# A change to a kernel

A Trainium2 kernel in Tile. Each change is traced through the code before it is run; then its result is given, and at the end why.

## The inputs

From the reference program:

~~~python
D_MODEL = 1024
BATCH = 1
SEQ = 1024
DEPTH = 2
HEAD_DIM = 64
N_HEADS = 4
GROUP_W = N_HEADS * HEAD_DIM
N_GROUPS = 4
D_MIX = N_GROUPS * GROUP_W
ROPE_THETA = 10000.0
ATT_BLOCK = 128
NEG = -1e30
LN_EPS = 1e-5
A_KV_HEADS = 2
A_WINDOW = 128
B_CONV = 4
B_CHUNK = 128
B_FBIAS_LO = 3.0
B_FBIAS_HI = 6.0
C_CHUNK = 64
C_EPS = 1e-6
CMP_LEN = 32
CMP_STRIDE = 16
SLC_LEN = 64
N_SEL = 8
NSA_WINDOW = 512
SLC_QBLOCK = 32
FORCE_SCORE = 1e6
DN_ALPHA = (2.0 * DEPTH) ** 0.25
DN_BETA = (8.0 * DEPTH) ** -0.25
SPLITS = (
    ('a_q', GROUP_W), ('a_k', A_KV_HEADS * HEAD_DIM), ('a_v', A_KV_HEADS * HEAD_DIM), ('a_z', GROUP_W),
    ('b_qk', 2 * GROUP_W), ('b_v', GROUP_W), ('b_if', 2 * N_HEADS), ('b_o', GROUP_W), ('b_z', GROUP_W),
    ('c_q', GROUP_W), ('c_f', GROUP_W), ('c_i', GROUP_W), ('c_z', GROUP_W),
    ('d_q', GROUP_W), ('d_kv', 6 * HEAD_DIM), ('d_g', 3 * N_HEADS), ('d_z', GROUP_W),
)
N_COLS = sum(size for _, size in SPLITS)
def setup_inputs(seed: int = 0) -> dict:
    key = jax.random.key(seed)
    ks = jax.random.split(key, 17)
    f32 = jnp.float32
    nrm = lambda k, shape, s: s * jax.random.normal(k, shape, f32)
    x = jax.random.normal(ks[0], (BATCH, SEQ, D_MODEL), f32)
    ln0_g = 1.0 + nrm(ks[1], (D_MODEL,), 0.02)
    ln0_b = nrm(ks[2], (D_MODEL,), 0.02)
    w_in = nrm(ks[3], (DEPTH, D_MODEL, N_COLS), D_MODEL ** -0.5)
    off_f = _col_offset('b_if') + N_HEADS
    b_in = nrm(ks[4], (DEPTH, N_COLS), 0.02)
    b_in = b_in.at[:, off_f:off_f + N_HEADS].add(jnp.linspace(B_FBIAS_LO, B_FBIAS_HI, N_HEADS, dtype=f32))
    a_sinks = nrm(ks[5], (DEPTH, N_HEADS), 0.5)
    b_conv_w = nrm(ks[6], (DEPTH, B_CONV, 2 * GROUP_W), B_CONV ** -0.5)
    b_conv_b = nrm(ks[7], (DEPTH, 2 * GROUP_W), 0.02)
    c_lb = nrm(ks[8], (DEPTH, GROUP_W), 0.5)
    c_norm_g = 1.0 + nrm(ks[9], (DEPTH, GROUP_W), 0.02)
    d_cmp_pe = nrm(ks[10], (DEPTH, 2, CMP_LEN, HEAD_DIM), 0.02)
    d_cmp_w1 = nrm(ks[11], (DEPTH, 2, CMP_LEN * HEAD_DIM, HEAD_DIM), (CMP_LEN * HEAD_DIM) ** -0.5)
    d_cmp_w2 = nrm(ks[12], (DEPTH, 2, HEAD_DIM, HEAD_DIM), HEAD_DIM ** -0.5)
    w_out = nrm(ks[13], (DEPTH, D_MIX, D_MODEL), DN_BETA * D_MIX ** -0.5)
    ln_g = 1.0 + nrm(ks[14], (DEPTH, D_MODEL), 0.02)
    ln_b = nrm(ks[15], (DEPTH, D_MODEL), 0.02)
    return {'x': x, 'ln0_g': ln0_g, 'ln0_b': ln0_b, 'w_in': w_in, 'b_in': b_in, 'a_sinks': a_sinks,
            'b_conv_w': b_conv_w, 'b_conv_b': b_conv_b, 'c_lb': c_lb, 'c_norm_g': c_norm_g,
            'd_cmp_pe': d_cmp_pe, 'd_cmp_w1': d_cmp_w1, 'd_cmp_w2': d_cmp_w2, 'w_out': w_out,
            'ln_g': ln_g, 'ln_b': ln_b}
def setup_inputs(seed=0):
    import zlib
    import numpy as np
    out = dict(_drawn_inputs(seed))
    spreads = {}
    factors = {'a_sinks': 8.0,
     'b_conv_b': 8.0,
     'c_lb': 6.222,
     'c_norm_g': 8.0,
     'd_cmp_pe': 8.0,
     'd_cmp_w1': 3.998}
    for name, (base, spread) in spreads.items():
        noise = np.random.default_rng([zlib.crc32(name.encode()), seed]).standard_normal(out[name].shape)
        drawn = base * np.exp(spread * noise) if base else spread * noise
        out[name] = jnp.asarray(drawn.astype(out[name].dtype))
    for name, factor in factors.items():
        out[name] = (out[name] * factor).astype(out[name].dtype)
    return out
~~~

## The kernel

This version passes the check below. Parts that the changes do not touch are left out, as marked.

~~~python
import math
from contextlib import ExitStack, nullcontext
import numpy as np
import concourse.bass as bass
import concourse.tile as tile
from concourse import mybir
from concourse._compat import with_exitstack
F32 = mybir.dt.float32
F32R = mybir.dt.float32r
BF16 = mybir.dt.bfloat16
I8 = mybir.dt.int8
AF = mybir.ActivationFunctionType
OP = mybir.AluOpType
AX = mybir.AxisListType
PSUM = bass.MemoryType.PSUM
T, D, DEPTH = 1024, 1024, 2
NT = T // 128
TH = T // 2
NTH = NT // 2
WB, AB, PB, PTB, PER_TILE = 6, 2, 6, 3, 1
SCALE_ORDER, SCALE_ACT = (1, 0, 3, 2), (1, 3)
HD, NH = 64, 4
HORD = (0, 2, 1, 3)
NEG = -1e30
LN_EPS = 1e-5
C_EPS = 1e-6
ALPHA = (2.0 * DEPTH) ** 0.25
BIG = 2.0 ** 63
ROPE_THETA = 10000.0
N_CMP = 63
LEVELS = [1, 2, 4, 8, 16, 32, 64]
OFF = {}
# ... lines 33 to 38 left out
N_COLS = _o
def _r(name, a=0, n=None):
    return list(range(OFF[name] + a, OFF[name] + a + n))
def _perm(base):
    return [base + 64 * (2 * g + r) + d for r in range(2) for g in range(2) for d in range(64)]
_kv = OFF['d_kv']
CHUNKS = {
# ... lines 46 to 62 left out
CH_OFF = {}
# ... lines 64 to 68 left out
COL_ORDER = [c for v in CHUNKS.values() for c in v]
FEAT = ['dx', 'dz', 'cz', 'cf', 'cq', 'az', 'bz', 'bo', 'bq', 'bk']
FB = {}
# ... lines 72 to 75 left out
N_FB = _o
Y_ROWS = _perm(0) + list(range(256, 768)) + _perm(768)
# ... lines 78 to 90 left out
    def tab(pos):
        ang = pos.astype(np.float32)[..., None] * inv
        cs, sn = np.cos(ang).astype(np.float32), np.sin(ang).astype(np.float32)
        return cs, sn
# ... lines 95 to 112 left out
    sel = np.zeros((128, 2, 4, 128), np.float32)
# ... lines 114 to 124 left out
def bc(ap, n, axis):
    dims = [list(x) for x in ap.ap]
    dims.insert(1 + axis, [0, n])
    return bass.AP(tensor=ap.tensor, offset=ap.offset, ap=dims)
def raw(ap, off, dims):
    return bass.AP(tensor=ap.tensor, offset=ap.offset + off, ap=[list(ap.ap[0])] + [list(d) for d in dims])
@with_exitstack
def tile_hybrid(ctx, tc, I, out, dbg=None, depth=DEPTH):
    nc = tc.nc
    V, S, G, PE, SY = nc.vector, nc.scalar, nc.gpsimd, nc.tensor, nc.sync
    def f(ap):
        return ap.bitcast(F32)
    const = ctx.enter_context(tc.tile_pool(name="const", bufs=1))
    fix = ctx.enter_context(tc.tile_pool(name="fix", bufs=1))
    wp = ctx.enter_context(tc.tile_pool(name="wp", bufs=2))
    sm = ctx.enter_context(tc.tile_pool(name="sm", bufs=1))
    mp = ctx.enter_context(tc.tile_pool(name="mp", bufs=1))
    pj = ctx.enter_context(tc.tile_pool(name="pj", bufs=2, space=PSUM))
    psS = ctx.enter_context(tc.tile_pool(name="psS", bufs=3, space=PSUM))
    psT = ctx.enter_context(tc.tile_pool(name="psT", bufs=2, space=PSUM))
    dram = ctx.enter_context(tc.tile_pool(name="dram", bufs=2, space=bass.MemoryType.DRAM))
    psO = ctx.enter_context(tc.tile_pool(name="psO", bufs=1, space=PSUM))
    def cload(name, shape, q=SY):
        t_ = const.tile(shape, F32, name=name + "_sb")
        q.dma_start(t_, I[name])
        return t_
    def row_bc(src):
        return bass.AP(tensor=src.tensor, offset=src.offset, ap=[[0, 128], [1, src.shape[-1]]])
    acc = fix.tile([128, NTH, D], F32, tag="acc", name="acc")
    SY.dma_start(acc[:, 0, :], I['x'][0:128, :])
    ident = cload('ident', [128, 128])
    S.preload_act_table_set("natural_log_exp_and_others")
    def norm(x_t, gb, spread=False, dst=None, halves=False):
        st = sm.tile([128, 2, 6], F32, tag="st", name="st", bufs=2)
        for j in range(2):
            V.bn_stats(out=st[:, j, :], in_=x_t[:, j * 512:(j + 1) * 512])
        mv = sm.tile([128, 2], F32, tag="mv", name="mv", bufs=2)
        V.bn_aggr(out=mv, in_=st)
        ve = sm.tile([128, 4], F32, tag="ve", name="ve", bufs=2)
# ... lines 164 to 168 left out
        if not spread:
            for c_ in cuts:
                mid = V.scalar_tensor_tensor(x_t[:, c_], x_t[:, c_], mv[:, 0:1], gb[0][:, c_], op0=OP.subtract, op1=OP.mult)
        with tc.issue_after(mid.ins) if halves else nullcontext():
            V.tensor_tensor(ve[:, 1:2], ve[:, 2:3], ve[:, 2:3], op=OP.mult)
        V.tensor_tensor(ve[:, 1:2], ve[:, 1:2], ve[:, 0:1], op=OP.mult)
# ... lines 175 to 182 left out
        for j, c_ in enumerate(cuts):
            end = V.scalar_tensor_tensor(x_t[:, c_], x_t[:, c_], ve[:, 3:4], gb[1][:, c_], op0=OP.mult, op1=OP.add)
            if dst is not None:
                (SY if j else S).dma_start(dst[:, c_], x_t[:, c_])
        return end
    def load_gb(g, b, tag=None):
        if tag is not None:
            gb2 = mp.tile([128, 2, D], F32, tag=tag, name="gb2")
            gb = [gb2[:, 0, :], gb2[:, 1, :]]
        else:
            gb = [mp.tile([128, D], F32, tag="P", name="gb", bufs=PB) for _ in range(2)]
        SY.dma_start(gb[0], row_bc(g))
        SY.dma_start(gb[1], row_bc(b))
        return gb
    gb0 = load_gb(I['ln0_g'], I['ln0_b'])
    raw0 = [wp.tile([128, 552], F32, tag="wraw", name="w_raw", bufs=2)[:, :512] for _ in range(2)]
    raw2 = mp.tile([128, 2, 512], F32, tag="P", name="w_raw2", bufs=PB)
    first_raw, splits = raw0 + [raw2[:, 0, :], raw2[:, 1, :]], {}
    for j in range(4):
        o_ = 8 * CH_OFF['dq'] + j * 512
# ... lines 203 to 209 left out
    masks = const.tile([128, 3, 128], F32R, name="masks_r")
    cmask = const.tile([128, NT, 64], F32R, name="cmask_r")
    identr = const.tile([128, 128], F32R, name="ident_r")
    rowok = const.tile([128, 1], F32, name="rowok_sb")
    rope_e = const.tile([32, 2, 64], F32, name="rope_e_sb")
    impk = const.tile([128, NTH, 2, 16], F32, name="impk_sb")
    lvm = const.tile([128, 7, 64], I8, name="lvm_i8")
    sel = const.tile([128, 1024], F32R, name="sel_sb")
    rowsel = const.tile([128, 8], F32, name="rowsel_sb")
    ones = const.tile([128, 128], F32, name="ones")
    G.memset(ones, 1.0)
    c_eps = const.tile([128, 1], F32, name="c_eps")
    G.memset(c_eps, C_EPS)
    ones2 = const.tile([128, 128], F32, name="ones2")
# ... lines 224 to 226 left out
    def load_consts():
        G.tensor_copy(identr, ident)
        for name, dst in (('masks', masks), ('cmask', cmask), ('lvm', lvm), ('sel', sel)):
            d2 = dst.rearrange("p a b -> p (a b)") if len(dst.shape) == 3 else dst
            n = d2.shape[1]
            m_ = mp.tile([128, 1024], F32, tag="P", name="m_", bufs=PB)
            SY.dma_start(m_[:, :n], I[name] if len(I[name].shape) == 2 else I[name].rearrange("p a b -> p (a b)"))
            G.tensor_copy(d2, m_[:, :n])
        for name, dst in (('rowok', rowok), ('rope_e', rope_e), ('impk', impk), ('rowsel', rowsel)):
            SY.dma_start(dst, I[name])
    hT = {}
    def to_feature(h_t, t):
        for j in range(2):
            ps = pj.tile([128, 512], F32, tag="pj", name="ps_t")
            for i in range(4):
                PE.transpose(ps[:, i * 128:(i + 1) * 128], h_t[:, (4 * j + i) * 128:(4 * j + i + 1) * 128], ident)
            hi = hT['hi'][:, 4 * j:4 * j + 4, t * 128:(t + 1) * 128]
            lo = hT['lo'][:, 4 * j:4 * j + 4, t * 128:(t + 1) * 128]
            p3 = ps.rearrange("p (a b) -> p a b", a=4)
            S.copy(out=hi, in_=p3)
            V.tensor_tensor(lo, p3, f(hi), op=OP.subtract)
    def load_piece(src, n, nk=2, w=None, raw_=None):
        if w is None:
            w = wp.tile([128, 2, 552], F32R, tag="W", name="w_split", bufs=WB)
        hi, lo = w[:, 0, :nk * n], w[:, 1, :nk * n]
        if raw_ is None:
            raw_ = wp.tile([128, 552], F32, tag="wraw", name="w_raw", bufs=2)[:, :nk * n]
            SY.dma_start(raw_, src)
        S.copy(out=hi, in_=raw_)
        splits['last'] = G.tensor_tensor(lo, raw_, f(hi), op=OP.subtract)
        if nk == 1:
            return hi, lo
        return hi.rearrange("p (k n) -> p k n", k=nk), lo.rearrange("p (k n) -> p k n", k=nk)
    def load_in(l, ch):
        n = len(CHUNKS[ch])
        o = 8 * CH_OFF[ch]
        return [load_piece(I['w_in'][l, :, o + 2 * q_ * n:o + 2 * (q_ + 1) * n], n,
                           raw_=first_raw.pop(0) if first_raw else None) for q_ in range(4)]
    def proj_tok(l, ch, evac, before=None):
        n = len(CHUNKS[ch])
        W = load_in(l, ch)
        bias = wp.tile([128, 276], F32, tag="bias", name="bias", bufs=1)
        SY.dma_start(bias[:, :n], row_bc(I['b_row'][l, CH_OFF[ch]:CH_OFF[ch] + n]))
        for t in range(NTH):
            if before is not None:
                before(t)
            ps = pj.tile([128, 512], F32, tag="pj", name="ps_p")
            for k in range(8):
                a = hT['hi'][:, k, t * 128:(t + 1) * 128]
                b = hT['lo'][:, k, t * 128:(t + 1) * 128]
                hi, lo = W[k // 2][0][:, k % 2, :], W[k // 2][1][:, k % 2, :]
                PE.matmul(ps[:, :n], a, hi, start=(k == 0), stop=False)
                PE.matmul(ps[:, :n], a, lo, start=False, stop=False)
                PE.matmul(ps[:, :n], b, hi, start=False, stop=(k == 7))
            evac(t, ps[:, :n], bias)
    def proj_feat(l, ch, evac):
        n = len(CHUNKS[ch])
        W = load_in(l, ch)
        for m in range(n // 128):
            ps = pj.tile([128, 512], F32, tag="pj", name="ps_f")
# ... lines 287 to 295 left out
    def sigmoid_to(e, src, nb):
        S.activation(out=e, in_=src, func=AF.Exp, scale=-1.0, bias=nb)
        V.tensor_scalar(e, e, BIG, None, op0=OP.min)
        S.activation(out=e, in_=e, func=AF.Ln, bias=1.0)
        S.activation(out=e, in_=e, func=AF.Exp, scale=-1.0)
    def rope(dst, src, H, ctab, stab, P=128, twice=False):
        t1 = sm.tile([128, 4, 64], F32, tag="rp1", name="rp1")[:P, :H]
        t2 = sm.tile([128, 4, 64], F32, tag="rp2", name="rp2")[:P, :H]
        G.tensor_tensor(t1.rearrange("p h (z d) -> p (h z) d", z=2), src.rearrange("p h (z d) -> p (h z) d", z=2),
                        bc(ctab, 2 * H, 0), op=OP.mult)
        sb = bc(stab, H, 0)
        G.tensor_tensor(t2[:, :, 0:32], src[:, :, 32:64], sb, op=OP.mult)
        G.tensor_tensor(t2[:, :, 32:64], src[:, :, 0:32], sb, op=OP.mult)
        if twice:
            t1, t2 = bc(t1, 2, 1), bc(t2, 2, 1)
        G.tensor_tensor(dst[..., 0:32], t1[..., 0:32], t2[..., 0:32], op=OP.subtract)
        G.tensor_tensor(dst[..., 32:64], t1[..., 32:64], t2[..., 32:64], op=OP.add)
    def stack_k(src, dst, P, w, extra=None):
        H = src.shape[1]
        ps = psT.tile([64, 4, 128], F32, tag="T", name="ps_k")
        for h in range(H):
            PE.transpose(ps[:, h, :P], src[:, h, :], ident[:P, :P])
        S.copy(out=dst[0:64], in_=ps[:, :H, :w])
        if extra is not None:
            S.copy(out=extra, in_=ps[:, 0, :w])
        V.tensor_tensor(dst[64:128], ps[:, :H, :w], f(dst[0:64]), op=OP.subtract)
    def stack_q(q_t):
        ps = psT.tile([128, 512], F32, tag="T", name="ps_q")
        for h in range(NH):
            PE.transpose(ps[:, h * 128:(h + 1) * 128], q_t[:, 128 * h:128 * h + 128], ident)
        A1 = mp.tile([128, 4, 128], F32R, tag="A1", name="A1", bufs=AB)
        A2 = mp.tile([128, 4, 128], F32R, tag="A2", name="A2", bufs=AB)
        a1 = A1.rearrange("p a b -> p (a b)")
        S.activation(out=a1, in_=ps, func=AF.Copy, scale=HD ** -0.5)
        V.scalar_tensor_tensor(A2.rearrange("p a b -> p (a b)"), ps, HD ** -0.5, f(a1), op0=OP.mult, op1=OP.subtract)
        return A1, A2
    def scores(i, k0, A1, A2, kcols, Kblk, weigh, win, sink=None, A3=None):
# ... lines 333 to 336 left out
        stt = sm.tile([128, 4, 2, 4], F32, tag="stt", name="stt", bufs=3)
        P = []
        for c, (a, b) in enumerate(cuts):
# ... lines 340 to 342 left out
            Pc = [mp.tile([128, 2, 512], F32, tag="P", name="P", bufs=PB) for _ in range(2)]
            P.append(Pc)
            for h0 in range(0, NH, hb):
                Sp = psS.tile([128, 512], F32, tag="S", name="S_ps")[:, :hb * n].rearrange("p (h k) -> p h k", h=hb)
# ... lines 347 to 396 left out
    def values(sc, Vt, O, first, last):
        k0, cuts, P = sc
        nk = cuts[-1][1] // 128
        for c, (a, b) in enumerate(cuts):
            for kb in range(a // 128, b // 128):
                ps = psT.tile([128, 4, 128], F32, tag="T", name="ps_pt")
                for h in range(NH):
                    PE.transpose(ps[:, h, :], P[c][h // 2][:, h % 2, kb * 128 - a:kb * 128 - a + 128], ident)
                PT = mp.tile([128, 4, 128], F32, tag="PT", name="PT", bufs=PTB)
                if kb % 2:
# ... lines 407 to 409 left out
                for g in range(2):
                    PE.matmul(O[64 * g:64 * g + 64, :], Vt(k0 + kb, g),
                              PT[:, 2 * g:2 * g + 2, :].rearrange("p a b -> p (a b)"),
                              start=(first and kb == 0), stop=(last and kb == nk - 1))
    lay, hd, later = {}, {}, []
    def groups(stage):
        l, hf = stage // 2, stage % 2
        T0 = NTH * hf
        if hf == 0:
            fb = sm.tile([128, 2, N_FB], F32, tag="fb", name="fb", bufs=2)
# ... lines 420 to 423 left out
        gi = sm.tile([128, NTH, 20], F32, tag="gi", name="gi")
        def pb(ch, m):
            j = FB[ch] + m
            return fb[:, 0, j:j + 1], fb[:, 1, j:j + 1]
        def new_y():
            return mp.tile([128, 2, 2, TH], F32R, tag="Y", name="Y")
        def y_split(Y, t, yf):
            y3 = yf.rearrange("p (a b) -> p a b", a=2)
            hi = Y[:, 0, :, t * 128:(t + 1) * 128]
            S.copy(out=hi, in_=y3)
            G.tensor_tensor(Y[:, 1, :, t * 128:(t + 1) * 128], y3, f(hi), op=OP.subtract)
        last = stage == 2 * depth - 1
        def load_out(grp, keep=(None,) * 4):
            return [load_piece(I['w_out'][l, grp, j], 512, 1, keep[j]) for j in range(4)]
        def out_proj(grp, Y, first, W=None, tiles=range(NTH), more=None):
            W = W or load_out(grp)
            for t in tiles:
                for c2 in range(2):
                    ps = pj.tile([128, 512], F32, tag="pj", name="ps_o")
                    terms = [(W, Y, t * 128)] + ([more + (0,)] if more else [])
                    for z, (W_, Y_, y0) in enumerate(terms):
                        for k in range(2):
                            hi, lo = W_[2 * c2 + k]
                            a = Y_[:, 0, k, y0:y0 + 128]
                            b = Y_[:, 1, k, y0:y0 + 128]
                            PE.matmul(ps, a, hi, start=(z == 0 and k == 0), stop=False)
                            PE.matmul(ps, a, lo, start=False, stop=False)
                            PE.matmul(ps, b, hi, start=False, stop=(k == 1 and z == len(terms) - 1))
                    a_ = acc[:, t, c2 * 512:(c2 + 1) * 512]
                    if first:
# ... lines 454 to 456 left out
            if dbg is not None and l == 0:
                yb = mp.tile([128, 2, TH], F32, tag="P", name="dbg_y", bufs=PB)
                V.tensor_tensor(yb, f(Y[:, 0]), f(Y[:, 1]), op=OP.add)
                SY.dma_start(dbg[hf, :, 2 * grp:2 * grp + 2, :], yb)
        def proj_silu(ch, Z, scale=None):
            def ev(m, ps):
                b, nb = pb(ch, m)
                z = Z[:, m, :]
                sigmoid_to(z, ps, nb)
                if scale is not None:
                    V.tensor_scalar(z, z, scale(m), None, op0=OP.mult)
                V.scalar_tensor_tensor(z, ps, b, z, op0=OP.add, op1=OP.mult)
            proj_feat(l, ch, ev)
        def new_z(nm):
            return mp.tile([128, 2, TH], F32, tag="Z", name=nm, bufs=2)
        def ev_q(dst):
            def ev(t, ps, bias):
                qt = sm.tile([128, 4, 64], F32, tag="qt", name="qt")
                V.tensor_tensor(qt, ps.rearrange("p (h d) -> p h d", h=4), bias[:, :256].rearrange("p (h d) -> p h d", h=4),
                                op=OP.add)
                rope(dst[:, t, :].rearrange("p (h z d) -> p h z d", h=4, z=2), qt, 4, cos[:, T0 + t, :], sin[:, T0 + t, :],
                     twice=True)
            return ev
        def ev_kv(dst, Vt, extra=None, rest=None, T1=T0):
            def ev(t, ps, bias):
                kt = sm.tile([128, 2, 64], F32, tag="qt", name="kt")
                V.tensor_tensor(kt.rearrange("p a b -> p (a b)"), ps[:, 0:128], bias[:, 0:128], op=OP.add)
                V.tensor_tensor(Vt[:, T1 + t].rearrange("p a b -> p (a b)"), ps[:, 128:256], bias[:, 128:256], op=OP.add)
                if rest is not None:
                    V.tensor_tensor(rest[:, t, :], ps[:, 256:276], bias[:, 256:276], op=OP.add)
                kr = sm.tile([128, 2, 64], F32, tag="kr", name="kr")
                rope(kr, kt, 2, cos[:, T0 + t, :], sin[:, T0 + t, :])
                c_ = slice((T1 + t) * 128, (T1 + t + 1) * 128)
                stack_k(kr, dst[:, 0:2, c_], 128, 128, extra=None if extra is None else extra[0:64, c_])
            return ev
        def group_D():
            hT['hi'] = fix.tile([128, 8, TH], F32R, tag="hThi", name="hT_hi")
            hT['lo'] = fix.tile([128, 8, TH], F32R, tag="hTlo", name="hT_lo")
            def bring(t):
                if stage == 0:
                    h_t = acc[:, t, :]
                    with (tc.issue_after(lay['n0'].ins) if t else nullcontext()):
                        lay['n0'] = norm(h_t, gb0, halves=True)
                else:
                    h_t = mp.tile([128, D], F32, tag="P", name="h_t", bufs=PB)
                    SY.dma_start(h_t, hd[hf][t])
                to_feature(h_t, t)
            if hf == 0:
                lay['Vd'] = mp.tile([128, NT, 2, 64], F32, tag="Vd", name="Vd")
                lay['KD'] = mp.tile([128, 3, T], F32R, tag="KD", name="KD")
                lay['vc'] = sm.tile([128, 128], F32, tag="vc", name="vc")
                G.memset(lay['vc'], 0.0)
                lay['Kc'] = sm.tile([128, 1, 64], F32R, tag="Kc", name="Kc")
                lay['xtail'] = sm.tile([128, 16], F32, tag="xtail", name="xtail")
            def block_rows():
                for j in range(2):
                    oh = mp.tile([16, 512], F32, tag="P", name="oh", bufs=PB)
                    SY.dma_start(oh, I['onehot'][:, 512 * j:512 * j + 512])
                    G.tensor_copy(lay['KD'][64:80, 2, 512 * j:512 * j + 512], oh)
            Vd, KD, vc, Kc, xtail = (lay[k] for k in ('Vd', 'KD', 'vc', 'Kc', 'xtail'))
            qd = mp.tile([128, NTH, 512], F32, tag="q", name="qd")
            proj_tok(l, 'dq', ev_q(qd), bring)
            if stage == 0:
                with tc.issue_after(splits['last'].ins):
                    load_consts()
            if hf == 0:
                with tc.issue_after(splits['last'].ins):
                    block_rows()
            yield
            XT = mp.tile([128, 2, 544], F32, tag="ca", name="XT")
            SY.dma_start(XT[:, :, 528:544], I['pe'][l])
            kv_rows = (slice(0, 64), slice(64, 128))
            if hf == 1:
                for z, rows in enumerate(kv_rows):
                    G.tensor_copy(XT[rows, z, 0:16], xtail[rows])
            def ev_dx(m, ps):
                b, nb = pb('dx', 0)
                for z, rows in enumerate(kv_rows):
                    S.activation(out=XT[rows, z, 16:528], in_=ps[rows], func=AF.Identity, bias=b[rows])
                    if hf == 0:
                        G.tensor_copy(xtail[rows], XT[rows, z, 512:528])
                V.tensor_copy(XT[64:128, 0, 0:528], XT[0:64, 0, 16:544])
                S.copy(out=XT[0:64, 1, 0:528], in_=XT[64:128, 1, 16:544])
            proj_feat(l, 'dx', ev_dx)
            yield
            w1 = [mp.tile([128, 16, 64], F32, tag="P", name="w1", bufs=PB) for _ in range(2)]
            for z in range(2):
                SY.dma_start(w1[z], I['w1'][l, :, z])
            w2 = sm.tile([128, 64], F32, tag="w2", name="w2")
            SY.dma_start(w2, I['w2'][l])
            nb_, x0, pc = (31, 16, 32) if hf == 0 else (32, 0, 33)
            Hps = psO.tile([128, 256], F32, tag="O", name="Hps")
            for j in range(16):
# ... lines 550 to 552 left out
            hb = sm.tile([128, 1], F32, tag="hb", name="hb")
            V.tensor_copy(hb, Hps[:, pc:pc + 1])
            hx = sm.tile([128, 32], F32, tag="hx", name="hx")
            V.tensor_scalar(hx, Hps[:, 0:32], hb[:, 0:1], None, op0=OP.add)
            hs = sm.tile([128, 32], F32, tag="hs", name="hs")
            sigmoid_to(hs, hx, 0.0)
            V.tensor_tensor(hx, hx, hs, op=OP.mult)
            c_ps = [psS.tile([32, 64], F32, tag="S", name="c_ps") for _ in range(2)]
            for z in range(2):
                PE.matmul(c_ps[z][0:nb_, :], hx[64 * z:64 * z + 64, 0:nb_], w2[64 * z:64 * z + 64, :], start=True, stop=True)
            for g in range(2):
                V.tensor_copy(vc[64 * g + 32 * hf:64 * g + 32 * hf + nb_, 64 * g:64 * g + 64], c_ps[1][0:nb_, :])
            kc = sm.tile([32, 2, 64], F32, tag="Ad", name="kc")
            G.memset(kc, 0.0)
            V.tensor_copy(kc[0:nb_, 0, :], c_ps[0][0:nb_, :])
            rope(kc[:, 1:2, :], kc[:, 0:1, :], 1, rope_e[:, hf, 0:32], rope_e[:, hf, 32:64], P=32)
            stack_k(kc[:, 1:2, :], Kc[:, :, 32 * hf:32 * hf + 32], 32, 32)
            proj_tok(l, 'dkv', ev_kv(KD, Vd, KD[:, 2, :], gi))
            gs = sm.tile([128, NTH, NH, 3], F32, tag="gs", name="gs")
# ... lines 572 to 575 left out
            gc = sm.tile([128, NTH, 2, 2], F32, tag="gc", name="gc")
# ... lines 577 to 579 left out
            Y = new_y()
            nc_ = 32 * (hf + 1)
            yield 'mix'
            def front(t):
# ... lines 584 to 586 left out
                if hf == 1:
                    A3 = mp.tile([80, 4, 128], F32R, tag="A3", name="A3", bufs=AB)
                    G.tensor_copy(A3[0:64], f(A2[0:64]))
                Sc = psS.tile([128, 512], F32, tag="S", name="Sc")
                Sc3 = Sc[:, :4 * nc_].rearrange("p (h n) -> p h n", h=4)
                PE.matmul(Sc3, identr, bc(cmask[:, i, :nc_], 4, 0), start=True, stop=False)
                for z, h in enumerate(HORD):
                    PE.matmul(Sc3[:, z, :], A1[:, h, :], Kc[:, 0, :nc_], start=False, stop=False)
                    PE.matmul(Sc3[:, z, :], A2[:, h, :], Kc[:, 0, :nc_], start=False, stop=(z == NH - 1))
                cs = sm.tile([128, 4, 4], F32, tag="cs", name="cs")
                V.tensor_reduce(out=cs[:, 0, :], in_=Sc3, axis=AX.X, op=OP.max)
                Pc = sm.tile([128, 4, 64], F32, tag="Ad", name="Pc")
                if hf == 0:
                    G.memset(Pc[:, :, 32:64], 0.0)
                P3 = Pc[:, :, :nc_]
                V.tensor_tensor(P3, Sc3, cs[:, 0, :].unsqueeze(2).to_broadcast([128, 4, nc_]), op=OP.subtract)
                S.activation(out=P3, in_=P3, func=AF.Exp)
                V.tensor_reduce(out=cs[:, 1, :], in_=P3, axis=AX.X, op=OP.add)
# ... lines 605 to 609 left out
                if hf == 1:
                    pn = sm.tile([128, 65], F32, tag="pn", name="pn")
# ... lines 612 to 615 left out
                    im = sm.tile([128, 4, 16], F32, tag="im", name="im")
# ... lines 617 to 629 left out
            def middle(t, fr):
                A1, A2, A3, Pc, im, win = fr
                if hf == 1:
                    mt = psT.tile([128, 128], F32, tag="T", name="mt")
                    PE.transpose(mt[0:16, :], im[:, 3, :], ident)
                    V.tensor_copy(A3[64:80], bc(mt[0:16, :], 4, 0))
                slc = scores(T0 + t, 0, A1, A2, lambda h, a, b: KD[:, 0, a:b], KD[0:80, 2, :] if hf else None,
                             gs[:, t, :, 1], 0, A3=A3)
                pcT = psT.tile([128, 2, 128], F32, tag="T", name="pcT")
                for r in range(2):
                    PE.transpose(pcT[:, r, :], Pc[:, 2 * r:2 * r + 2, :].rearrange("p a b -> p (a b)"), ident)
                PcT = mp.tile([128, 4, 128], F32, tag="PT", name="PcT", bufs=PTB)[:, 0:2, :]
                S.copy(out=PcT, in_=pcT)
                O = psO.tile([128, 256], F32, tag="O", name="O")
# ... lines 644 to 650 left out
            for t in range(NTH):
# ... lines 652 to 658 left out
                yf = sm.tile([128, 256], F32, tag="yf", name="yf", bufs=2)
                gated = V.tensor_tensor(yf.rearrange("p (a b) -> p a b", a=2), O.rearrange("p (a b) -> p a b", a=2),
                                        Zd[:, :, t * 128:(t + 1) * 128], op=OP.mult)
                y_split(Y, t, yf)
                with tc.issue_after(gated.ins):
                    for t_ in ((0, 1), (2, 3), (), ())[t]:
                        if later_[t_:]:
# ... lines 666 to 668 left out
        def group_C():
            Vc = mp.tile([128, NTH, 256], F32, tag="Vrec", name="Vc")
            proj_tok(l, 'ci', lambda t, ps, bias: V.tensor_tensor(Vc[:, t, :], ps, bias[:, :256], op=OP.add))
            yield
            if hf == 0:
                cg = sm.tile([128, 2], F32, tag="cg", name="cg")
                SY.dma_start(cg, I['cng'][l])
                lb = sm.tile([128, 2, 8], F32, tag="lb", name="lb")
# ... lines 677 to 679 left out
                else:
                    SY.dma_start(lb[:, :, 0:2], I['clb'])
                    V.tensor_reduce(out=lb[:, :, 2:3], in_=lb[:, :, 0:2], axis=AX.X, op=OP.max)
                    V.tensor_tensor(lb[:, :, 0:2], lb[:, :, 0:2], lb[:, :, 2:3].to_broadcast([128, 2, 2]), op=OP.subtract)
                    S.activation(out=lb[:, :, 0:2], in_=lb[:, :, 0:2], func=AF.Exp)
                    V.tensor_reduce(out=lb[:, :, 2:3], in_=lb[:, :, 0:2], axis=AX.X, op=OP.add)
                    V.reciprocal(lb[:, :, 3:4], lb[:, :, 2:3])
                    V.tensor_tensor(lb[:, :, 0:2], lb[:, :, 0:2], lb[:, :, 3:4].to_broadcast([128, 2, 2]), op=OP.mult)
                    V.tensor_tensor(lb[:, :, 4:5], lb[:, :, 0:1], lb[:, :, 1:2], op=OP.add)
                    V.tensor_tensor(lb[:, :, 6:7], lb[:, :, 4:5], lb[:, :, 0:1], op=OP.subtract)
                    V.tensor_scalar(lb[:, :, 7:8], lb[:, :, 6:7], -1.0, 1.0, op0=OP.mult, op1=OP.add)
                lay['cg'], lay['lb'] = cg, lb
                lay['St'] = sm.tile([128, 2, 64], F32, tag="St", name="St")
            cg, lb, St = lay['cg'], lay['lb'], lay['St']
            KQ = mp.tile([128, 2, NTH, 2, 128], F32, tag="KQ", name="KQ")
            ca = mp.tile([128, NTH, 2, 128], F32, tag="ca", name="ca")
            def ev_cf(m, ps):
                b, nb = pb('cf', m)
                s = ca[:, :, m, :]
                sigmoid_to(s, ps.rearrange("p (c t) -> p c t", c=4), nb)
                V.tensor_scalar(s, s, lb[:, m, 7:8], lb[:, m, 6:7], op0=OP.mult, op1=OP.add)
                V.tensor_scalar(KQ[:, 0, :, m, :], s, -1.0, 1.0, op0=OP.mult, op1=OP.add)
                V.tensor_scalar(s, s, 1.0 / BIG, None, op0=OP.max)
                S.activation(out=s, in_=s, func=AF.Ln)
# ... lines 704 to 708 left out
            def ev_cq(m, ps):
                b, nb = pb('cq', m)
                s, p3 = KQ[:, 1, :, m, :], ps.rearrange("p (c t) -> p c t", c=4)
                sigmoid_to(s, p3, nb)
                V.scalar_tensor_tensor(s, p3, b, s, op0=OP.add, op1=OP.mult)
# ... lines 714 to 718 left out
            Y = new_y()
            yield 'mix'
            def front(c):
                a2 = ca[:, c].rearrange("p m t -> p (m t)")
                E = [mp.tile([128, 4, 256], F32, tag="P", name="E", bufs=PB) for _ in range(2)]
# ... lines 724 to 735 left out
                qe = sm.tile([128, 256], F32, tag="qe", name="qe", bufs=2)
                S.activation(out=qe, in_=a2, func=AF.Exp)
                dec = sm.tile([128, 2], F32, tag="dec", name="dec", bufs=3)
# ... lines 739 to 748 left out
                Ad = sm.tile([128, 2, 2, 64], F32, tag="Ad", name="Ad")
                for part in range(2):
                    SAB = [psS.tile([128, 4, 2, 64], F32, tag="S", name="S_ab") for _ in range(2)]
# ... lines 752 to 775 left out
                Af = mp.tile([128, 2, 2, 128], F32, tag="A1", name="Af", bufs=AB)
# ... lines 777 to 784 left out
            for c in range(NTH):
# ... lines 786 to 789 left out
                if i < NT - 1:
                    kt_ps = psT.tile([128, 256], F32, tag="T", name="kt_ps")
                    for ct in range(2):
                        PE.transpose(kt_ps[:, ct * 128:(ct + 1) * 128], E[1][:, 3, ct * 128:(ct + 1) * 128], ident)
                    kh = sm.tile([128, 4, 64], F32, tag="kh", name="kh")
                    S.copy(out=kh.rearrange("p a b -> p (a b)"), in_=kt_ps)
                O = psO.tile([128, 256], F32, tag="O", name="Oc")
# ... lines 797 to 807 left out
                if i < NT - 1:
                    s_ps = psT.tile([128, 2, 64], F32, tag="T", name="s_ps")
# ... lines 810 to 820 left out
                sq = sm.tile([128, 256], F32, tag="sq", name="sq")
                S.activation(out=sq, in_=O, func=AF.Square)
                ms = psT.tile([128, 256], F32, tag="T", name="ms")
# ... lines 824 to 827 left out
                yf = sm.tile([128, 256], F32, tag="yf", name="yfc", bufs=2)
# ... lines 829 to 833 left out
        def group_A():
            if hf == 0:
                lay['Va'] = mp.tile([128, NTH + 1, 2, 64], F32, tag="Va", name="Va")
                lay['KA'] = mp.tile([128, 2, TH + 128], F32R, tag="KA", name="KA")
                lay['sk'] = sm.tile([128, 2, NH], F32, tag="sk", name="sk")
# ... lines 839 to 846 left out
            qa = mp.tile([128, NTH, 512], F32, tag="q", name="qa")
# ... lines 848 to 852 left out
            Y = new_y()
            yield 'mix'
            def front(t):
                i = T0 + t
                A1, A2 = stack_q(qa[:, t, :])
                k0 = max(0, i - 1)
                return scores(i, k0, A1, A2,
                              lambda h, a, b: KA[:, h // 2, 128 * (k0 - T0 + 1) + a:128 * (k0 - T0 + 1) + b], None,
                              None, 128, sink=sk)
            fr = front(0)
            yield 'front'
            for t in range(NTH):
# ... lines 865 to 867 left out
                O = psO.tile([128, 256], F32, tag="O", name="Oa")
                values(sc, lambda kb, g: Va[:, kb - T0 + 1, g, :], O, True, True)
                yf = sm.tile([128, 256], F32, tag="yf", name="yfa", bufs=2)
# ... lines 871 to 880 left out
        def group_B():
            Vb = mp.tile([128, NTH, NH, 65], F32, tag="Vrec", name="Vb")
            G.memset(Vb[:, :, :, 64:65], 1.0)
            def ev_bv(t, ps, bias):
                V.tensor_tensor(Vb[:, t, :, 0:64], ps.rearrange("p (h d) -> p h d", h=4),
                                bias[:, :256].rearrange("p (h d) -> p h d", h=4), op=OP.add)
            proj_tok(l, 'bv', ev_bv)
            yield
            QK = mp.tile([128, 4, TH], F32, tag="KQ", name="QK")
            if hf == 0:
                lay['cw'] = sm.tile([128, 4, 5], F32, tag="cw", name="cw")
                SY.dma_start(lay['cw'], I['convw'][l])
                lay['ct'] = sm.tile([128, 4, 3], F32, tag="ctail", name="ctail")
                G.memset(lay['ct'], 0.0)
                lay['Cs'] = sm.tile([128, 2, 2, 65], F32, tag="Cs", name="Cs")
                G.memset(lay['Cs'], 0.0)
                lay['m'] = sm.tile([128, 1], F32, tag="mcar", name="mcar")
            cw, ctail, Cs, mcar = lay['cw'], lay['ct'], lay['Cs'], lay['m']
            def ev_conv(base):
                def ev(m, ps):
                    j = base + m
                    b, nb = pb('bq' if base == 0 else 'bk', m)
                    if m == 0:
                        lay['xc'] = mp.tile([128, 2, 3 + TH], F32, tag="ca", name="xc")
# ... lines 905 to 917 left out
            def gate_z():
                Zb = new_z("Zb")
                proj_silu('bz', Zb)
                return Zb
            def gate_o(Zb):
                sb = mp.tile([128, 2, TH], F32, tag="ca", name="sb")
                def ev_bo(m, ps):
                    b, nb = pb('bo', m)
                    s = sb[:, m, :]
                    sigmoid_to(s, ps, nb)
                    G.tensor_tensor(Zb[:, m, :], Zb[:, m, :], s, op=OP.mult)
                proj_feat(l, 'bo', ev_bo)
# ... lines 930 to 933 left out
            lf = mp.tile([128, 4, 128], F32, tag="PT", name="lf", bufs=PTB)
# ... lines 935 to 944 left out
            r_ps = psT.tile([128, 2, 128], F32, tag="T", name="r_ps")
            for z in range(2):
                PE.transpose(r_ps[:, z, :], lf[:, z, :], ident)
            R = mp.tile([128, 4, 128], F32, tag="A2", name="R", bufs=AB)
            rB, rU, rM, rE = (R[:, z, :] for z in range(4))
            rk = sm.tile([128, 4], F32, tag="rk", name="rk")
            rk2 = sm.tile([128, 2, 128], F32, tag="hb4", name="rk2")
            RH = sm.tile([128, 128], F32R, tag="RH", name="RH")
# ... lines 953 to 966 left out
            RB = mp.tile([128, 6, 128], F32R, tag="RB", name="RB")
# ... lines 968 to 974 left out
            u_ps = psT.tile([128, 2, 128], F32, tag="T", name="u_ps")
            PE.transpose(u_ps[:, 0, :], rU, ident)
            PE.transpose(u_ps[:, 1, :], rB, ident)
            uc = sm.tile([128, 2, 4, 4], F32, tag="uc", name="uc")
# ... lines 979 to 986 left out
            Y = new_y() if not last else None
            yield 'mix'
            def front(c):
                i = T0 + c
                cs_ = slice(c * 128, (c + 1) * 128)
                SW = [psS.tile([128, 512], F32, tag="S", name="SW") for _ in range(2)]
# ... lines 993 to 1002 left out
                W = mp.tile([128, 4, 128], F32, tag="A1", name="Wb", bufs=AB)
# ... lines 1004 to 1006 left out
                wl = sm.tile([128, 2, 4], F32, tag="wl", name="wl", bufs=3)
                G.tensor_copy(wl[:, 0, :], W[:, :, 127])
                PTb = mp.tile([128, 4, 128], F32, tag="PT", name="PTb", bufs=PTB)
# ... lines 1010 to 1013 left out
                xb = psT.tile([128, 2, 128], F32, tag="T", name="xb")
                PE.matmul(xb, sel[:, 512 + c * 128:512 + (c + 1) * 128], RB[:, 4:6, :], start=True, stop=True)
                WE = sm.tile([128, 2, 128], F32, tag="sq", name="WE")
                S.activation(out=WE, in_=xb, func=AF.Exp)
                G.tensor_copy(wl[:, 1, 0:2], WE[:, :, 127])
                if i > 0:
                    qw = sm.tile([128, 2, 128], F32, tag="qe", name="qw", bufs=2)
                    G.tensor_tensor(qw, QK[:, 0:2, cs_], WE, op=OP.mult)
                return PTb, qw, wl
            if l < depth - 1:
                hd[hf] = dram.tile([NTH, 128, D], F32, tag=f"hs{hf}", name=f"hs{hf}")
            def finish(t, gb):
                dst = out[(T0 + t) * 128:(T0 + t + 1) * 128, :] if l == depth - 1 else hd[hf][t]
                if T0 + t == NT - 1 and l == depth - 1:
                    norm(acc[:, t, :], gb, dst=dst)
                else:
                    norm(acc[:, t, :], gb, spread=True)
                    SY.dma_start(dst, acc[:, t, :])
            def mixed(c, fr, hb):
                i = T0 + c
                PTb, qw, wl = fr
                ND = psO.tile([128, NH, 65], F32, tag="O", name="ND")
# ... lines 1036 to 1040 left out
                dn = sm.tile([128, 2, NH], F32, tag="dn", name="dn", bufs=2)
# ... lines 1042 to 1046 left out
            def gated(c, hb, Zb):
                h_ps = psT.tile([128, 2, 128], F32, tag="T", name="h_ps")
                for p in range(2):
                    PE.transpose(h_ps[:, p, :], hb[:, 2 * p:2 * p + 2, :].rearrange("p a b -> p (a b)"), ident)
                if Zb is None:
                    Zb = gate_z()
                    gate_o(Zb)
                yf = sm.tile([128, 256], F32, tag="yf", name="yfb", bufs=2)
                V.tensor_tensor(yf.rearrange("p (a b) -> p a b", a=2), h_ps, Zb[:, :, c * 128:(c + 1) * 128], op=OP.mult)
                return Zb, yf
            def state(c, wl):
# ... lines 1058 to 1060 left out
                kt_ps = psT.tile([128, 256], F32, tag="T", name="ktb_ps")
                for p in range(2):
                    PE.transpose(kt_ps[:, p * 128:(p + 1) * 128], QK[:, 2 + p, c * 128:(c + 1) * 128], ident)
                kw = sm.tile([128, 4, 64], F32, tag="kh", name="kw")
                V.tensor_tensor(kw, kt_ps.rearrange("p (h d) -> p h d", h=4),
                                wl[:, 0, :].unsqueeze(2).to_broadcast([128, 4, 64]), op=OP.mult)
                s_ps = psT.tile([128, 2, 2, 65], F32, tag="T", name="sb_ps")
# ... lines 1068 to 1079 left out
            if last:
                hbs = mp.tile([128, NTH, NH, 64], F32, tag="P", name="hbs", bufs=PB)
# ... lines 1082 to 1088 left out
            if last:
                gb = load_gb(I['ln_g'][l], I['ln_b'][l])
                k3 = mp.tile([128, 3, 2, 512], F32R, tag="KD", name="wo_k")
                k1 = mp.tile([128, 2, 512], F32R, tag="Vd", name="wo_v")
                WA, WB_ = load_out(0), load_out(1, [k3[:, 0], k3[:, 1], k3[:, 2], k1])
                for c in range(NTH):
                    YB = mp.tile([128, 2, 2, 128], F32R, tag="P", name="YB", bufs=PB)
# ... lines 1096 to 1102 left out
            for c in range(NTH):
# ... lines 1104 to 1106 left out
                hb = sm.tile([128, NH, 64], F32, tag="hb4", name="hb4")
# ... lines 1108 to 1112 left out
            if not last:
                out_proj(1, Y, False)
                def norm_later(t):
                    if t == 0:
                        gn = mp.tile([128, D], F32, tag="gn", name="gn")
                        bn = mp.tile([128, D], F32, tag="Z", name="bn", bufs=2)
                        SY.dma_start(gn, row_bc(I['ln_g'][l]))
                        SY.dma_start(bn, row_bc(I['ln_b'][l]))
                        lay['gb'] = [gn, bn]
                    finish(t, lay['gb'])
                    SY.dma_start(acc[:, t, :], hd[1 - hf][t])
                later.extend([norm_later] * NTH)
        return [group_D(), group_C(), group_A(), group_B()]
    def norm_ahead(t):
        if t == 0:
            lay['gb'] = load_gb(I['ln0_g'], I['ln0_b'])
            hd[1] = dram.tile([NTH, 128, D], F32, tag="hs1", name="hd1")
        h_t = mp.tile([128, D], F32, tag="P", name="h_a", bufs=PB)
        SY.dma_start(h_t, I['x'][(NTH + t) * 128:(NTH + t + 1) * 128, :])
        norm(h_t, lay['gb'], spread=True)
        SY.dma_start(hd[1][t], h_t)
    def projections(g_, n):
        for _ in range(n):
            if next(g_) == 'mix':
                return True
        return False
# ... lines 1139 to 1153 left out
def prep(inputs):
    g = {k: np.asarray(v) for k, v in inputs.items()}
    L = g['w_in'].shape[0]
# ... lines 1157 to 1169 left out
    a['cng'] = np.ascontiguousarray(g['c_norm_g'].reshape(L, 2, 128).transpose(0, 2, 1))
    def pairs(v):
        lo, hi = v[:, :, :16], v[:, :, 16:]
        kv = [np.concatenate([lo[:, 0], hi[:, 0]], 2), np.concatenate([hi[:, 1], lo[:, 1]], 2)]
        return np.ascontiguousarray(np.stack(kv, 1).swapaxes(2, 3).swapaxes(1, 2))
# ... lines 1175 to 1179 left out
def build(arrays, depth=DEPTH, debug=False):
    import concourse.bacc as _bacc
    nc = _bacc.Bacc("TRN2", target_bir_lowering=False, num_devices=1, dynamic_dma_scratch_size=1024)
    I = {k: nc.dram_tensor(f"in_{k}", v.shape, mybir.dt.from_np(v.dtype), kind="ExternalInput").ap()
         for k, v in arrays.items()}
    out = nc.dram_tensor("out_0", [T, D], F32, kind="ExternalOutput").ap()
    dbg = nc.dram_tensor("dbg", [2, 128, 8, TH], F32, kind="ExternalOutput").ap() if debug else None
    with tile.TileContext(nc, schedule_with_timeline_sim=True) as tc:
        tile_hybrid(tc, I, out, dbg=dbg, depth=depth)
    return nc
def kernel(**inputs):
    from concourse.bass_utils import run_bass_kernel_spmd as _run
    arrays = prep(inputs)
    nc = build(arrays)
    r = _run(nc, [{f"in_{k}": v for k, v in arrays.items()}], core_ids=[0])
    return np.asarray(r.results[0]["out_0"]).reshape(1, T, D)
~~~

## The check

Each version is built for the chip and then run in the instruction-level simulator with its race detector on. The run must end, and the outputs must be finite and agree with the reference within bounds. A version can fail by a data race, a semaphore race, a deadlock, NaN or inf, wrong values, a read of memory that it has not written, or a refusal by the build. The simulator fills memory that was never written with NaN and refuses most reads of bytes that still belong to an earlier tile. Tile gives a tile its slot at its first write; tiles of one tag take their slots in the order in which the code first writes them, while other ready work may be reordered; a deadlock over slots is found when the kernel is built.

## Change 1, to the kernel above

~~~diff
--- before.py
+++ after.py
@@ -224,14 +224,17 @@
     G.memset(ones2, 0.0)
     for j in range(2):
         G.memset(ones2[64 * j:64 * j + 64, 64 * j:64 * j + 64], 1.0)
-    def load_consts():
-        G.tensor_copy(identr, ident)
-        for name, dst in (('masks', masks), ('cmask', cmask), ('lvm', lvm), ('sel', sel)):
+    def cast_consts(pairs):
+        for name, dst in pairs:
             d2 = dst.rearrange("p a b -> p (a b)") if len(dst.shape) == 3 else dst
             n = d2.shape[1]
             m_ = mp.tile([128, 1024], F32, tag="P", name="m_", bufs=PB)
             SY.dma_start(m_[:, :n], I[name] if len(I[name].shape) == 2 else I[name].rearrange("p a b -> p (a b)"))
             G.tensor_copy(d2, m_[:, :n])
+    def load_consts():
+        G.tensor_copy(identr, ident)
+        cast_consts((('masks', masks), ('cmask', cmask)))
+    def load_small():
         for name, dst in (('rowok', rowok), ('rope_e', rope_e), ('impk', impk), ('rowsel', rowsel)):
             SY.dma_start(dst, I[name])
     hT = {}
@@ -431,7 +434,7 @@
             y3 = yf.rearrange("p (a b) -> p a b", a=2)
             hi = Y[:, 0, :, t * 128:(t + 1) * 128]
             S.copy(out=hi, in_=y3)
-            G.tensor_tensor(Y[:, 1, :, t * 128:(t + 1) * 128], y3, f(hi), op=OP.subtract)
+            return G.tensor_tensor(Y[:, 1, :, t * 128:(t + 1) * 128], y3, f(hi), op=OP.subtract)
         last = stage == 2 * depth - 1
         def load_out(grp, keep=(None,) * 4):
             return [load_piece(I['w_out'][l, grp, j], 512, 1, keep[j]) for j in range(4)]
@@ -517,11 +520,7 @@
             qd = mp.tile([128, NTH, 512], F32, tag="q", name="qd")
             proj_tok(l, 'dq', ev_q(qd), bring)
             if stage == 0:
-                with tc.issue_after(splits['last'].ins):
-                    load_consts()
-            if hf == 0:
-                with tc.issue_after(splits['last'].ins):
-                    block_rows()
+                load_small()
             yield
             XT = mp.tile([128, 2, 544], F32, tag="ca", name="XT")
             SY.dma_start(XT[:, :, 528:544], I['pe'][l])
@@ -568,6 +567,11 @@
             rope(kc[:, 1:2, :], kc[:, 0:1, :], 1, rope_e[:, hf, 0:32], rope_e[:, hf, 32:64], P=32)
             stack_k(kc[:, 1:2, :], Kc[:, :, 32 * hf:32 * hf + 32], 32, 32)
             proj_tok(l, 'dkv', ev_kv(KD, Vd, KD[:, 2, :], gi))
+            with tc.issue_after(splits['last'].ins):
+                if stage == 0:
+                    load_consts()
+                if hf == 0:
+                    block_rows()
             gs = sm.tile([128, NTH, NH, 3], F32, tag="gs", name="gs")
             gsv = gs.rearrange("p t a b -> p t (a b)")
             S.activation(out=gsv, in_=gi[:, :, 0:12], func=AF.Exp, scale=-1.0)
@@ -659,7 +663,10 @@
                 yf = sm.tile([128, 256], F32, tag="yf", name="yf", bufs=2)
                 gated = V.tensor_tensor(yf.rearrange("p (a b) -> p a b", a=2), O.rearrange("p (a b) -> p a b", a=2),
                                         Zd[:, :, t * 128:(t + 1) * 128], op=OP.mult)
-                y_split(Y, t, yf)
+                low = y_split(Y, t, yf)
+                if stage == 0 and t < 2:
+                    with tc.issue_after(low.ins):
+                        cast_consts(((('lvm', lvm),), (('sel', sel),))[t])
                 with tc.issue_after(gated.ins):
                     for t_ in ((0, 1), (2, 3), (), ())[t]:
                         if later_[t_:]:
~~~

### Trace

1. The diff in order.
 - Hunk 1: `load_consts` splits into `cast_consts(pairs)` (staging tile `m_`, tag "P", 6 slots), `load_consts` (`identr`, `masks`, `cmask`) and `load_small` (four plain DMAs). `lvm` and `sel` leave it.
 - Hunk 2: `y_split` returns its Pool instruction.
 - Hunk 3: after the `dq` projection only `load_small()` remains. The casts and `block_rows` go.
 - Hunk 4: `load_consts` (stage 0) and `block_rows` (hf 0) move behind the `dkv` projection. They touch tag "P" and `KD[64:80, 2, :]`.
 - Hunk 5: in D's loop at stage 0, t = 0 casts `lvm` and t = 1 casts `sel`, both under `issue_after(low.ins)`.

2. Syntax and shapes.
`cast_consts(((('lvm', lvm),), (('sel', sel),))[t])` indexes a tuple of two. At t = 0 it passes `(('lvm', lvm),)` and at t = 1 `(('sel', sel),)`, so `for name, dst in pairs` unpacks a name and a tile each time. The guard `t < 2` keeps t = 2 and 3 out. Widths are masks 3*128 = 384, cmask 8*64 = 512, lvm 7*64 = 448 and sel 1024, all within `m_[:, :1024]`. `sel` has two dimensions and takes the `else dst` arm. The Pool copies from F32 SBUF to F32R or I8 SBUF are the old instructions, with no PSUM operand, so the Trainium skill's PSUM rule on GpSimd is not touched. No tile is added, so space does not grow.

3. Are `identr` and `cmask` written before their first read?
The printed reader is `PE.matmul(Sc3, identr, bc(cmask[:, i, :nc_], 4, 0), ...)` in D's `front`, defined after `yield 'mix'`. `load_consts()` now stands after `proj_tok(l, 'dkv', ...)` and before that yield, so the write is traced first. Between the old and new places come `ev_dx`, the w1 matmuls, `stack_k` and `ev_kv`. The printed transposes there use `ident`, not `identr`. Lines 550-552 are left out, but their surroundings show Hps built from XT and w1. `masks` has readers in `scores`, partly left out, which D calls only in front or middle. The order holds for these.

4. Who needs the small constants?
`rope(kc[:, 1:2, :], ..., rope_e[:, hf, 0:32], ...)` stands in D's third segment. `load_small()` stands before the first `yield`, so `rope_e` is written earlier in trace order. `rowok`, `impk` and `rowsel` come at the same point as before. Their DMAs without `issue_after` lose nothing: that context adds edges only to instructions on Pool, and these are on SY.

5. Can the one-hot rows be clobbered or missed?
`block_rows` writes `KD[64:80, 2, 512*j:512*j+512]` for j = 0, 1, which is columns 0 to 1023. `ev_kv` gets `KD[:, 2, :]` as `extra` and writes `extra[0:64, c_]`, partitions 0 to 63 of plane 2. The low part goes to `dst[64:128]` with `dst[:, 0:2, c_]`, planes 0 and 1. The two writes are disjoint, so swapping their order changes no byte.
The reader is `KD[0:80, 2, :] if hf else None`, one stage later. Stage 2 repeats this with a new KD tile under hf == 0, then stage 3 reads it. KD's first write is now the `stack_k` copy. Its slot comes from stage 1's KD, whose readers are traced earlier.

6. The edge to `splits['last']`.
At the new place it is the low-part subtract of dkv's fourth piece, since `load_in` runs at the head of `proj_tok`. It needs a W slot and a raw tile. dkv's pieces wait on W tiles released by the dq and dx matmuls, and none of those needs `m_` or `oh`. The edge points to an earlier Pool instruction, so it makes no cycle.

7. P slots around the move.
Before, the order of first writes was gb0 (2), raw2 (1), m_ (4), oh (2), w1 (2). Now it is gb0 (2), raw2 (1), w1 (2), m_ (2), oh (2). The sixth slot serves the first m_. The next needs gb0 or raw2 back: gb0 ends with the four norms in `bring`, raw2 with dq's splits, w1 with the Hps matmuls. All precede m_ in the trace and need no later P tile. At stage 2 h_t (4, in `bring`), w1 (2) and oh (2) follow one another. No wait closes on itself.

8. P slots in D's loop, t = 0.
Before `low` come the win pair and slc pair of t = 0, and possibly the win pair of t = 1 if the left-out lines 652-658 call the next front. That makes up to 6, with m_ (lvm) seventh. It waits for an earlier pair to be freed by `values`, which takes PT and psT tiles only. The m_ DMA on SY has no edge to `low`; the Pool copy has. Can `low` need something behind m_? It reads `yf` and Y's high part, which come from O and Zd, all traced earlier. The copy then frees m_. The slc pair of t = 1 takes "P" slots next.

9. The same at t = 1.
slc(1) and win(1) take four of the six. A possible win(2) fills the rest, and m_ (sel) takes what `values` of t = 1 frees. The state is win(2) 2, m_ 1, which leaves three slots. m_ itself goes back after `low` of t = 1. At t = 2 and 3 nothing is added. The `later_` work is in a separate `issue_after(gated.ins)` block on Vector, not nested with the Pool one, so the two kinds of edge do not cross.

10. Are `lvm` and `sel` read before D's t = 0 and t = 1?
The printed read of `sel` is in B's front, `sel[:, 512 + c * 128:...]`, with others possible in B's left-out lines 953-966. The list is `[group_D(), group_C(), group_A(), group_B()]`, so B at stage 0 starts after D's loop. `lvm` has no printed reader. Its 7 levels of 64 fit either C's `SAB` work (752-775 left out) or D's `if hf == 1` part (617-629 left out). D's part runs at stage 1. C's part sits in `front`, after C's 'mix'. `projections` stops at 'mix', so projections run early do not reach it. The driver, lines 1139-1153, is left out. If it called C's `front(0)` ahead of D's t = 0 body, `lvm` would be read unwritten. That stays the one unseen point. C's front also takes two E tiles of tag "P", which beside D's six-slot use makes such an early call unlikely.

11. Data order of the new accesses.
Each m_ is written by DMA and read by Pool, and each constant is written by Pool and read by another engine. These are tracked tile accesses, for which semaphores are generated. The Trainium skill's DMA page says data has landed only at the full completion count. The SY-to-Pool dependence through m_ is an ordinary tracked one, and no manual wait or increment is changed.

12. Weighing.
Shapes, slot order, KD rows and the Pool edges all close. The riskiest new access is the late write of `lvm`, closed as far as printed by `yield 'mix'` in front of C's `front` and by the cast already standing at D's t = 0. The forecast is a pass, with the left-out driver as the remaining doubt.

Verdict before the run: it passes the check (chance of passing: 86 in 100).

### Result

The version passed the check. It also gave the right result on a Trainium2 chip.

## Why change 1 passed

A near version read memory that it had not written, or went out of bounds:

~~~text
RuntimeError: Attempt to read data for sbuf tensor rope_e_sb_111 (id: 19) accessed memory that's uninitialized
~~~

From that version to this one:

~~~diff
--- before.py
+++ after.py
@@ -235,4 +235,5 @@
         G.tensor_copy(identr, ident)
         cast_consts((('masks', masks), ('cmask', cmask)))
+    def load_small():
         for name, dst in (('rowok', rowok), ('rope_e', rope_e), ('impk', impk), ('rowsel', rowsel)):
             SY.dma_start(dst, I[name])
@@ -519,4 +520,6 @@
             qd = mp.tile([128, NTH, 512], F32, tag="q", name="qd")
             proj_tok(l, 'dq', ev_q(qd), bring)
+            if stage == 0:
+                load_small()
             yield
             XT = mp.tile([128, 2, 544], F32, tag="ca", name="XT")
~~~

The riskiest place was `rope_e`, because its reader lies between the old and the new position of `load_consts()`. In D's third segment, `rope(kc[:, 1:2, :], kc[:, 0:1, :], 1, rope_e[:, hf, 0:32], ...)` runs before `proj_tok(l, 'dkv', ...)`, while the casts now follow that projection. The change keeps the DMA of `rope_e` ahead by putting it in `load_small()`, called at stage 0 right after the `dq` projection.

In the near version those DMAs still stood inside `load_consts`, so at stage 0 `rope` was traced before any write to `rope_e`. The message names that tile: `rope_e_sb_111 ... uninitialized`. The rule comes from the code and the message: a tracked dependence joins a read only to writes that the code places before it, so a later DMA cannot feed it.

The other constants bear the delay as far as printed. `identr` and `cmask` are first used in D's `front`, after `load_consts()`. `sel` has its printed read in B's `front`, after D's casts. `block_rows` fills `KD[64:80, 2, :]`, which `ev_kv` does not touch and which `scores` receives only `if hf`. The readers of `lvm` are left out. The passing run shows that they come late enough.

The trace in hindsight. The forecast was right. Step 4 decided it: `load_small()` stands before the first `yield`, ahead of the `rope` that reads `rope_e`. The last step, though, ranked `lvm` as the riskiest access rather than `rope_e`, where the near version failed. The counts hold: widths 384, 512, 448 and 1024; at most six "P" slots in use, with two for the window pair and one for `m_` in step 9. Steps 3, 8, 9 and 10 rested partly on left-out lines: the readers of `masks`, when the next front is called, and who reads `lvm`. The pass settles for this program that no slot deadlock arises and that `lvm` is written before its read.

To carry over. When a group of constant loads is moved later, find the first reader of each constant separately. Any constant whose reader lies between the old and the new place, as `rope_e` does here, needs its load left ahead of that reader.
